# A change to a kernel

A Trainium2 kernel in raw Bass. Each change is traced through the code before it is run; then its result is given, and at the end why.

## The inputs

From the reference program:

~~~python
D_MODEL = 1024
BATCH = 1
SEQ = 1024
DEPTH = 1
M_WIDTH = D_MODEL // 2
M_HEADS = 4
M_HEAD_DIM = M_WIDTH // M_HEADS
M_CHUNK = 64
M_CONV = 4
N_WIDTH = D_MODEL - M_WIDTH
N_HEADS = 8
N_KV_GROUPS = 2
N_HEAD_DIM = N_WIDTH // N_HEADS
KV_WIDTH = N_KV_GROUPS * N_HEAD_DIM
CMP_BLOCK = 32
CMP_STRIDE = 16
CMP_HIDDEN = 2 * N_HEAD_DIM
SLC_BLOCK = 64
SLC_TOPK = 16
WINDOW = 512
NSA_Q_BLOCK = 32
ROPE_THETA = 10000.0
MOE_GROUPS = 4
EXPERTS_PER_GROUP = 8
N_EXPERTS = MOE_GROUPS * EXPERTS_PER_GROUP
TOP_K_IN_GROUP = 2
EXPERT_FF = D_MODEL // 2
MOE_ROW_BLOCK = 128
RMS_EPS = 1e-6
IN_WIDTHS = (M_WIDTH, M_WIDTH, M_WIDTH, M_WIDTH, M_HEADS, M_HEADS, N_WIDTH, KV_WIDTH, KV_WIDTH, KV_WIDTH, KV_WIDTH, KV_WIDTH, KV_WIDTH, 3 * N_HEADS)
IN_WIDTH = sum(IN_WIDTHS)
kernel_name = 'hybrid_mlstm_nsa_hmoe_block'
~~~

The reference program's inputs, by name, type and shape:

~~~text
x: float32 [1, 1024, 1024]
c: float32 [1, 1024]
positions: int32 [1, 1024]
ada_w: float32 [1, 1024, 6144]
ada_b: float32 [1, 6144]
norm_mix_pre: float32 [1, 1024]
norm_mix_post: float32 [1, 1024]
norm_ffn_pre: float32 [1, 1024]
norm_ffn_post: float32 [1, 1024]
w_in: float32 [1, 1024, 3360]
mlstm_conv_w: float32 [1, 4, 1024]
mlstm_gate_b: float32 [1, 8]
mlstm_head_norm: float32 [1, 512]
cmp_pe_k: float32 [1, 32, 64]
cmp_w1_k: float32 [1, 2048, 128]
cmp_w2_k: float32 [1, 128, 64]
cmp_pe_v: float32 [1, 32, 64]
cmp_w1_v: float32 [1, 2048, 128]
cmp_w2_v: float32 [1, 128, 64]
w_out: float32 [1, 1024, 1024]
router_grp_w: float32 [1, 1024, 4]
router_grp_b: float32 [1, 4]
router_exp_w: float32 [1, 1024, 32]
router_exp_b: float32 [1, 32]
expert_w1: float32 [1, 32, 1024, 512]
expert_w3: float32 [1, 32, 1024, 512]
expert_w2: float32 [1, 32, 512, 1024]
~~~

## The kernel

This version passes the check below. Parts that the changes do not touch are left out, as marked.

~~~python
from contextlib import ExitStack
import numpy as np
import concourse.bass as bass
from concourse import mybir
F32 = mybir.dt.float32
I32 = mybir.dt.int32
BF16 = mybir.dt.bfloat16
ALU = mybir.AluOpType
ACT = mybir.ActivationFunctionType
AX = mybir.AxisListType
P = 128
S = D = 1024
NT = S // P
KT = D // P
CH = S // 512
HD = 64
NH = 8
MH = 4
MW = 512
NEG = -1e30
# ... lines 21 to 27 stand in the diff
HT = 0
COS, SIN = 8192, 9216
CONV = 10240
MKT = 12294
V1 = MKT + 4096
# ... lines 33 to 41 left out
MH_SCALE = float(np.float32(P ** -0.5))
TWO_PI = 2 * np.pi
PI2_MID = float(np.round((TWO_PI - 6.28125) * 2 ** 21) / 2 ** 21)
# ... lines 45 to 48 left out
SLOT = [0, 4096, 8192, QT, QT + 4096, MQT, YM, MKT, MKT + 4096, MKT + 8192]
NS = 10
ORDER = [0, 27, 1, 28, 2, 29, 14, 7, 3, 30, 15, 8, 16, 17, 4, 9, 18, 19, 10, 20, 5, 21, 11, 22, 23, 12, 6, 24, 25, 13, 26, 31]
CAP_STEPS = (7, 14, 27)
def rows_of(place):
    return P - 32 * sum(place >= c for c in CAP_STEPS)
def parts_of(rows):
    return {P: (P,), 96: (64, 32), 64: (64,), 32: (32,)}[rows]
STEP_ROWS = [rows_of(place) for place in ORDER]
# ... lines 58 to 62 left out
USES = weight_uses()
EARLY = [(n, q) for q in range(NE) if ORDER[q] < 3 for n in (1, 3, 2)]
LOADS = EARLY + [u for u in USES if u not in EARLY]
# ... lines 66 to 70 left out
OVER_SLOT = [[SLOT_OF[USES[len(LOADS) - NS + 3 * s + j]] for j in range(3)] for s in range(2)]
OVER_FILLS = [[16 * fills[j] for j in slots] for slots in OVER_SLOT]
STORES = [0, 0]
for rows in STEP_ROWS:
    STORES.append(STORES[-2] + sum({P: 32, 64: 32, 32: 64}[width] for width in parts_of(rows)))
LOAD_AT = {item: v for v, item in enumerate(LOADS)}
def job_list():
# ... lines 78 to 89 left out
    jobs += [("S", 0), ("kr", 0)]
    for c in range(NT):
        jobs += [("mo", c)]
        jobs += [("S", c + 1)] * (c + 1 < NT) + [("kr", c + 1)] * (c + 2 < NT) + [("num", c, p) for p in range(2)]
# ... lines 94 to 97 left out
        before = [("xT2", t - 1, 0), ("xT2", t - 1, 1)] if t else []
# ... lines 99 to 124 left out
def build(nc, d, out):
    JOB = job_list()
    ITEMS = ring_items(d)
    with ExitStack() as ctx:
        def sem(name):
            return ctx.enter_context(nc.semaphore(name))
        arena = ctx.enter_context(nc.sbuf_tensor("arena", [P, WORDS], F32))
        ps = ctx.enter_context(nc.psum_tensor("ps", [P, 8, 512], F32))
        def view(at, *shape, parts=P):
            n = int(np.prod(shape))
            v = arena[0:parts, at:at + n]
            if len(shape) == 2:
                v = v.rearrange("p (a b) -> p a b", b=shape[1])
            if len(shape) == 3:
                v = v.rearrange("p (a b c) -> p a b c", b=shape[1], c=shape[2])
            return v
        small = [SMALL]
        def tiny(*shape, parts=P, dt=F32):
            at = small[0]
            small[0] += int(np.prod(shape))
            assert small[0] <= WORDS
            v = view(at, *shape, parts=parts)
            return v if dt is F32 else v.bitcast(dt)
# ... lines 148 to 168 left out
        at = [RING0]
# ... lines 170 to 195 left out
        gcols = tiny(4, 32)
        a_old = tiny(32)
        k_pair = tiny(2, HD)
        v_pair = tiny(2, HD)
        w2c = tiny(2, HD)
        hbias = tiny(2)
        freq = tiny(2)
        gm_col = tiny(2, KT)
        inv_den, ssq4, rs4, factor = (tiny(2, MH) for _ in range(4))
        eps_col = tiny(1)
        nmax = tiny(8)
        nmax_c = tiny(8)
        sums = tiny(2, 3, 8)
        rsum = tiny(3, 8)
        hop = tiny(2, parts=32)
        hop2 = tiny(3, parts=32)
        hop4 = tiny(8, 2, parts=4)
        hop5 = tiny(8, 2, parts=4)
        gm32 = tiny(1, parts=32)
        vec = view(V1 + 2048, P, parts=124)
        hid = [view(KCT + 1040 * a, 2, 64) for a in range(2)]
        pos_i, pos_f, ang, turns = view(MKT, S).bitcast(I32), view(MKT + S, S), view(MKT + 2 * S, S), view(MKT + 3 * S, S)
        d_hop = nc.dram_tensor("d_hop", (32, 2), F32).ap()
        d_hop2 = nc.dram_tensor("d_hop2", (32, 2), F32).ap()
        d_nmx = nc.dram_tensor("d_nmx", (32, P), F32).ap()
        d_old = nc.dram_tensor("d_old", (32, 1), F32).ap()
# ... lines 222 to 247 left out
        probs = {"s": [[view(S * (4 * g + h), S) for h in range(4)] for g in range(2)],
                 "w": [[view(MKT + 640 * (4 * g + h), 640) for h in range(4)] for g in range(2)]}
        probs_c = view(KCT, 4, 2, HD)
        probs_T = [[view(MKT + 5120 + 512 * (2 * i + g), 512) for g in range(2)] for i in range(2)]
        out_T = [view(MKT + 7168 + 512 * k, 512) for k in range(2)]
        scaled = [view(KCT + 512 + 512 * k, 8, HD) for k in range(2)]
        mask_s, mask_w = view(10240, S), view(10240 + S, 640)
        zero_row = view(KCT + 1792, 256)
        ones_sq = view(MKT + 9472, P)
        lower, ones_b = (view(MKT + 9600 + 64 * i, P // 2).bitcast(BF16) for i in range(2))
        E0 = MKT
# ... lines 259 to 263 left out
        logits = view(MKT + 9728, NT, 36)
        w_router = view(MKT + 10016, KT, 36)
        b_router = view(MKT + 10304, 36)
# ... lines 267 to 273 stand in the diff
        tok_hot = view(RING0 + 2 * NT * P, 2 * NT * NB).bitcast(BF16).rearrange("p (n a b) -> p n a b", a=2, b=NB)
        pair_cmp = view(RING0, NE, NE)
        gm_row, gf_row = view(VV, D), view(VV + D, D)
        diag = [yT[0], yT[1]]
        ys, y_base, rs_y, xs_, rs_x = tiny(2), tiny(1), tiny(1), tiny(1), tiny(2)
        w_shift = view(E0 + 4 * D, KT, 36)
# ... lines 280 to 286 stand in the diff
            v = view(ra[0], *shape)
            ra[0] += int(np.prod(shape))
            assert ra[0] <= RING0 + 8192
            return v if dt is F32 else v.bitcast(dt)
        mg, sg_, ig, m1, i1, m2, i2, e2 = (route(NT) for _ in range(8))
        dg, eqg, ohg = route(NT, 4), route(NT, 4), route(NT, 4)
        lin, eqe, cand, oh1, oh2 = (route(NT, 8) for _ in range(5))
        prod = route(NT, 4, 8)
        hot2 = route(2, NT * NE)
        hot = [hot2[:, k, :].rearrange("p (t g e) -> p t g e", g=4, e=8) for k in range(2)]
        rank, slot, far = (route(NT, NE) for _ in range(3))
        hots = route(NT * NE // 2).bitcast(BF16).rearrange("p (t e) -> p t e", e=NE)
        tile_part = route(NB)
        counts = route(NE, NT)
        picked = view(RING0 + 1024, 2, NT * NE)
        segment, run_sum = view(RING0 + 2944, NE, NT), view(RING0 + 3200, NE, NT)
        key, place, shrink, cap, excess, over, over_inc, base, jump, ones32, own = (route(NE) for _ in range(11))
# ... lines 304 to 311 stand in the diff
        w_down = [view(at_, 4, D) for at_ in SLOT]
        xg = [view(RING0 + D * i, D) for i in range(2)]
        xgT = [view(RING0 + D * (2 + i), KT, P) for i in range(2)]
        yo = [view(RING0 + D * (4 + i), D) for i in range(2)]
# ... lines 316 to 318 left out
        idx_col = [tiny(1, dt=I32) for _ in range(2)]
        sum_g, rs_g = tiny(2), tiny(2)
        assert small[0] <= late_end
        NG = NT
        NACC = 4
# ... lines 324 to 327 left out
        y2 = [view(y_slots[2 + i // 4] + D * (i % 4), D) for i in range(NG)]
        junk_g = view(y_slots[4], D)
# ... lines 330 to 335 stand in the diff
        turn_done, turned_read = [[sem(f"{n}{g}") for g in range(2)] for n in ("turn_done", "turned_read")]
        pv_done, out_copied, heads_done = sem("pv_done"), sem("out_copied"), sem("heads_done")
# ... lines 338 to 346 left out
        idx_ready = [sem(f"idx_ready{i}") for i in range(2)]
        xg_in = [sem(f"xg_in{i}") for i in range(2)]
        xg_turned, xgT_ready = sem("xg_turned"), sem("xgT_ready")
        up_half, up_done, silu_done, hid_done = sem("up_half"), sem("up_done"), sem("silu_done"), sem("hid_done")
# ... lines 351 to 357 stand in the diff
        y_in = [sem(f"y_in{i}") for i in range(NT)]
        g_scaled, g_added, g_sq, g_sqrt, g_done = (sem(n) for n in ("g_scaled", "g_added", "g_sq", "g_sqrt", "g_done"))
# ... lines 360 to 409 left out
        for i, (t, kind, b) in enumerate(steps):
# ... lines 411 to 413 left out
            first = [n for n in now if after and n[0:2] == after[0:2]]
            for n in first:
# ... lines 416 to 418 left out
            for n in now:
                if n not in first:
# ... lines 421 to 461 left out
            def link(ins):
                count[0] += 1
                ins.then_inc(step, 1)
                eng.wait_ge(step, count[0])
# ... lines 466 to 471 left out
        def _(sp):
# ... lines 473 to 497 left out
            with nc.allow_non_contiguous_dma(reason="small gate weights and columns, once"):
                for a, n in enumerate("kv"):
                    src = d["cmp_pe_" + n].rearrange("(j o) d -> o d j", o=2)
                    for o in range(2):
                        sp.dma_start(pairs_kv[a][o * HD:(o + 1) * HD, S:S + 16], src[o]).then_inc(const_in, 16)
            sp.dma_start(w2c[:, 0, :], d["cmp_w2_k"]).then_inc(const_in, 16)
            sp.dma_start(w2c[:, 1, :], d["cmp_w2_v"]).then_inc(const_in, 16)
            sp.dma_start(gate_b, d["mlstm_gate_b"].broadcast_to([P, 8])).then_inc(const_in, 16)
            sp.dma_start(freq, d["rope_cols"]).then_inc(const_in, 16)
            sp.dma_start(pos_i, d["positions"].broadcast_to([P, S])).then_inc(const_in, 16)
# ... lines 508 to 511 left out
            sp.dma_start(bc, d_nmx.rearrange("r l -> (r l)").rearrange("(a n) -> a n", a=1).broadcast_to([P, 32 * P])
                         .rearrange("p (h c l) -> p h c l", h=MH, c=NT)).then_inc(decay_in, 16)
            sp.dma_start(a_old, d_old.rearrange("r a -> a r").broadcast_to([P, 32])).then_inc(decay_in, 16)
# ... lines 515 to 523 left out
            sp.dma_start(b_router[:, 0:4], d["router_grp_b"].broadcast_to([P, 4])).then_inc(const_in, 16)
            sp.dma_start(b_router[:, 4:36], d["router_exp_b"].broadcast_to([P, NE])).then_inc(const_in, 16)
# ... lines 526 to 529 left out
            for b in range(NB):
                r = 0 if b >= NE else rows_of(b)
                if r < P:
                    sp.dma_start(d_y[b * P + r:(b + 1) * P, :].rearrange("p (a n) -> p a n", a=4),
                                 zero_row[r:P, :].unsqueeze(1).broadcast_to([P - r, 4, 256])).then_inc(y_zeroed, 16)
            sp.wait_ge(stage_end["D"], 4)
            def load_weight(j, n, e):
                src = d[f"expert_w{n}"][bass.ds(e, 1)]
                if n == 2:
                    sp.dma_start(w_down[j], src.rearrange("a (k p) n -> p (a k) n", p=P)).then_inc(w_in[j], 16)
                else:
                    sp.dma_start(w_up[j], src.rearrange("a (p k) n -> p (a k) n", p=P)).then_inc(w_in[j], 16)
            def load_static(v):
                n, q = LOADS[v]
                load_weight(SLOT_OF[LOADS[v]], n, ORDER[q])
            def slot_free(use):
# ... lines 546 to 548 left out
                elif n == 3:
                    sp.wait_ge(up_done, q + 1)
                else:
                    sp.wait_ge(down_done, q + 1)
# ... lines 553 to 556 left out
            for t in range(NT):
                sp.wait_ge(x2_done, t + 1)
                to = out[t * P:(t + 1) * P, :] if t < NACC else d_x2[(t - NACC) * P:(t - NACC + 1) * P, :]
                sp.dma_start(to, xt[t % 2]).then_inc(x2_stored[t % 2], 16)
                sp.wait_ge(xn2_done, t + 1)
                sp.dma_start(d_xn[t * P:(t + 1) * P, :], xn2[t % 2]).then_inc(xn_stored[t % 2], 16)
# ... lines 563 to 573 left out
            load_static(7)
            for s in range(2):
                sp.wait_ge(xn_stored[s], 16 * NT // 2)
# ... lines 577 to 583 stand in the diff
                if v >= NS:
# ... lines 585 to 606 stand in the diff
                sp.wait_ge(g_done, t + 1)
                sp.dma_start(out[t * P:(t + 1) * P, :], y1[t]).then_inc(out_stored, 16)
            sp.wait_ge(out_stored, 16 * (NT - NACC))
        @block.gpsimd
        def _(pool):
            link = chain(pool, pool_step)
            link(nc.gpsimd.memset(ident, 0.0))
            link(nc.gpsimd.affine_select(out=ident, in_=ident, compare_op=ALU.not_equal, fill=1.0, base=0,
# ... lines 615 to 619 left out
            nc.gpsimd.affine_select(out=cmask, in_=cmask, compare_op=ALU.is_ge, fill=NEG, base=-31,
# ... lines 621 to 639 left out
            for c in range(NT):
                nc.gpsimd.affine_select(out=bc[:, :, c, :], in_=bc[:, :, c, :], compare_op=ALU.is_ge, fill=NEG, base=0,
# ... lines 642 to 647 left out
            for m in (mask_s[:, S - P:S], mask_w[:, 512:640]):
                nc.gpsimd.affine_select(out=m, in_=m, compare_op=ALU.is_ge, fill=NEG, base=0,
                                        pattern=[[-1, P]], channel_multiplier=1)
            nc.gpsimd.affine_select(out=mask_w[:, 0:P], in_=mask_w[:, 0:P], compare_op=ALU.is_gt, fill=NEG, base=0,
# ... lines 652 to 654 left out
            link(nc.gpsimd.memset(ones_sq, 1.0))
            link(nc.gpsimd.memset(ones_b, 1.0))
            link(nc.gpsimd.memset(lower, 0.0))
# ... lines 658 to 664 stand in the diff
            for e in range(3):
                nc.gpsimd.memset(key_bias[:, e:e + 1], float(1000000 * (3 - e) + NE - 1 - e))
            nc.gpsimd.iota(tile_no, [[0, 2], [1, NT]], base=-2 * NT, channel_multiplier=0, allow_small_or_imprecise_dtypes=True)
# ... lines 668 to 672 left out
            pool.wait_ge(y_zeroed, 16 * (NB - CAP_STEPS[0]))
# ... lines 674 to 677 left out
            def gather_rows(q):
                rows, place = STEP_ROWS[q], ORDER[q]
                if q >= 2:
                    pool.wait_ge(xg_turned, q - 1)
                pool.indirect_dma_start(xg[q % 2][0:rows, :], None, d_xn,
                                        bass.IndirectOffsetOnAxis(ap=row_tok[0:rows, place:place + 1], axis=0),
                                        bounds_check=S - 1, oob_is_err=False).then_inc(xg_in[q % 2], 16)
# ... lines 685 to 704 stand in the diff
                for k, y in enumerate((y1, y2)):
                    pool.indirect_dma_start(y[t], None, d_y,
                                            bass.IndirectOffsetOnAxis(ap=dest[:, k, t:t + 1], axis=0)).then_inc(y_in[t], 16)
# ... lines 708 to 718 left out
        def _(act):
            link = chain(act, act_step)
            was_read(act, "vec")
            nc.scalar.activation(sc_rep, cols[:, 80:88].unsqueeze(2).broadcast_to([P, KT, 32]), ACT.Silu).then_inc(silu_c, 1)
# ... lines 723 to 934 left out
            def gated(q, s, rows):
                act.wait_ge(up_half, q + 1)
                for width in parts_of(rows):
                    if width == P:
                        last = nc.scalar.activation(act1[s], ps[:, 2, :], ACT.Silu)
                    elif width == 64:
                        last = nc.scalar.activation(act1[s][64:128, :], ps[0:64, 2, :], ACT.Silu)
                    else:
                        last = nc.scalar.activation(hid_e[s][64:128, 0:256], ps[0:64, 3, 0:256], ACT.Silu)
# ... lines 944 to 950 stand in the diff
                            act.dma_start(to[64 * n:64 * n + 64, :], yo[s][64 * n:64 * n + 64, :]).then_inc(y_stored[s], 16)
                    elif width == 64:
                        for n in range(2):
                            act.dma_start(to[0:64, 512 * n:512 * n + 512], yo[s][64 * n:64 * n + 64, 0:512]).then_inc(y_stored[s], 16)
                    else:
                        for n in range(4):
                            act.dma_start(to[rows - 32:rows, 256 * n:256 * n + 256], yo[s][32 * n:32 * n + 32, 512:768])\
                               .then_inc(y_stored[s], 16)
            for q in range(NE):
                gated(q, q % 2, STEP_ROWS[q])
# ... lines 961 to 978 stand in the diff
            def scale_first(t):
                act.wait_ge(y_in[t], 32)
# ... lines 981 to 993 left out
        def _(pe):
# ... lines 995 to 1162 left out
            for e in EVENTS:
                if e[0] == "scores":
# ... lines 1165 to 1176 left out
                    else:
                        src = kslT if kind == "s" else kwnT
                        first, n = P * key_blocks(t, kind)[0], key_count(t, kind)
# ... lines 1180 to 1292 left out
            for n in range(2 * NT):
                if n % 4 == 0:
                    pe.wait_ge(slots_hot, n // 4 + 1)
                last = nc.tensor.matmul(b[:, 0:2 * NB], lane_hot[:, n, :], tok_hot[:, n].rearrange("p a b -> p (a b)"),
                                        start=(n == 0), stop=(n == 2 * NT - 1))
            last_of(last)
            end_stage(pe, "E")
            def f_turn(q, s, rows, landed, first=False):
                pe.wait_ge(xg_in[s], 16 * landed)
                if not first:
                    pe.wait_ge(xgT_ready, q)
                for k in range(KT):
                    last = nc.tensor.transpose(turned_at(k, rows), xg[s][0:rows, k::KT], ident[0:rows, 0:rows])
                last.then_inc(xg_turned, 1)
            def f_up(q, s, rows, slots, loaded):
                pe.wait_ge(xgT_ready, q + 1)
                if rows == P:
                    for n in range(2):
                        pe.wait_ge(w_in[slots[n]], loaded[n])
                        for k in range(KT):
                            last = nc.tensor.matmul(ps[:, 2 + n, :], xgT[s][:, k, :], w_up[slots[n]][:, k, :],
                                                    start=(k == 0), stop=(k == KT - 1))
                        last.then_inc((up_half, up_done)[n], 1)
                    return
                for n in range(2):
                    pe.wait_ge(w_in[slots[n]], loaded[n])
                for width in parts_of(rows):
                    lo, span = rows - 32 if width == 32 else 0, 512 * width // 64
                    for k in range(KT):
                        for j in range(P // width):
                            n, at_ = span * j // 512, span * j % 512
                            last = nc.tensor.matmul(ps[width * j:width * j + width, 2 if width == 64 else 3, 0:span],
                                                    xgT[s][:, k, lo:lo + width], w_up[slots[n]][:, k, at_:at_ + span],
                                                    start=(k == 0), stop=(k == KT - 1))
                            if k == KT - 1 and at_ + span == 512 and width == parts_of(rows)[-1]:
                                last.then_inc((up_half, up_done)[n], 1)
            def f_turn_hidden(q, s, rows):
                pe.wait_ge(hid_done, q + 1)
                if rows >= 64:
                    wide = parts_of(rows)[0]
                    for k in range(4):
                        last = nc.tensor.transpose(ps[:, 4 + s, wide * k:wide * k + wide], hid_e[s][0:wide, P * k:P * k + P],
                                                   ident[0:wide, 0:wide])
                if rows % 64:
                    at_ = 4 * (rows - 32)
                    for k in range(2):
                        last = nc.tensor.transpose(ps[:, 4 + s, at_ + 64 * k:at_ + 64 * k + 64], act1[s][0:64, P * k:P * k + P],
                                                   ident[0:64, 0:64])
                last.then_inc(hid_turned, 1)
            def f_down(q, s, rows, slot, loaded, first=False):
                pe.wait_ge(hidT_ready, q + 1)
                pe.wait_ge(w_in[slot], loaded)
                if not first:
                    pe.wait_ge(yo_ready, q)
                for width in parts_of(rows):
                    for k in range(4):
                        if width == 32:
                            at_ = 4 * (rows - 32) + 64 * (k % 2) + 32 * (k // 2)
                        else:
                            at_ = width * k
                        span = min(512, D * width // P)
                        for j in range(D // span):
                            if width == P:
                                dst = ps[:, 6 + j, :]
                            else:
                                dst = ps[width * j:width * j + width, 6 if width == 64 else 7, 0:span]
                            last = nc.tensor.matmul(dst, hid_T[s][:, at_:at_ + width], w_down[slot][:, k, span * j:span * j + span],
                                                    start=(k == 0), stop=(k == 3))
                last.then_inc(down_done, 1)
            def place_of(n, q):
                return SLOT_OF[(n, q)], FILLS[(n, q)]
            def static_up(q):
                places = [place_of(n, q) for n in (1, 3)]
                f_up(q, q % 2, STEP_ROWS[q], [j for j, _ in places], [w for _, w in places])
            def static_down(q):
                slot, loaded = place_of(2, q)
                f_down(q, q % 2, STEP_ROWS[q], slot, loaded, q == 0)
            f_turn(0, 0, STEP_ROWS[0], 1, True)
            for q in range(NE):
                static_up(q)
                if q + 1 < NE:
                    f_turn(q + 1, (q + 1) % 2, STEP_ROWS[q + 1], (q + 1) // 2 + 1)
                if q:
                    static_down(q - 1)
# ... lines 1377 to 1395 stand in the diff
            link = chain(dve, dve_step)
            V = nc.vector
# ... lines 1398 to 1410 left out
            def sum_modulation(i):
# ... lines 1412 to 1415 left out
                w, to = ring[ring_slot[it]], ada_sum[i // 4][:, i % 4, :]
                link(V.tensor_scalar(to, w[:, 0, :], sc_col[:, 0:1], None, ALU.mult))
                for k in range(1, KT):
                    ins = V.scalar_tensor_tensor(to, w[:, k, :], sc_col[:, k:k + 1], to, ALU.mult, ALU.add)
# ... lines 1420 to 1427 left out
            V.tensor_reduce(one_of_32, ident[:, 0::32], AX.X, ALU.add).then_inc(one_ready, 1)
# ... lines 1429 to 1444 left out
            for n, (dst, turn, back) in enumerate(((sin, 0.0, 0.0), (cos, 0.25, float(np.pi / 2)))):
                link(V.tensor_scalar(turns, ang, 1.0 / TWO_PI, turn, ALU.mult, ALU.add))
                link(V.tensor_scalar(turns, turns, ROUND, None, ALU.add))
                link(V.tensor_scalar(turns, turns, ROUND, None, ALU.subtract))
# ... lines 1449 to 1459 left out
            V.tensor_tensor(gi_cols, g[:, 0:MH, :], gate_b[:, 0:MH].unsqueeze(2).broadcast_to([P, MH, NT]), ALU.add)
            V.tensor_tensor(gf_cols, g[:, MH:2 * MH, :], gate_b[:, MH:2 * MH].unsqueeze(2).broadcast_to([P, MH, NT]),
# ... lines 1462 to 1612 left out
            for e in EVENTS:
                if e[0] == "scores":
# ... lines 1615 to 1617 left out
                    if kind == "c":
# ... lines 1619 to 1624 left out
                        V.tensor_tensor(probs_c.rearrange("p h g n -> p (h g) n"), b,
                                        nmax_c.unsqueeze(2).broadcast_to([P, 8, HD]), ALU.add).then_inc(row_max, 1)
# ... lines 1627 to 1674 left out
            V.tensor_tensor(w_shift, w_router, mod[:, 24:32].unsqueeze(2).broadcast_to([P, KT, 36]), ALU.mult).then_inc(router_scaled, 1)
            dve.wait_ge(router_scaled, 1)
            V.tensor_tensor(w_router, w_router, scale2.unsqueeze(2).broadcast_to([P, KT, 36]), ALU.mult).then_inc(router_scaled, 1)
# ... lines 1678 to 1701 left out
            for t in range(NT):
# ... lines 1703 to 1708 left out
                for n in range(2):
                    half = slice(512 * n, 512 * n + 512)
# ... lines 1711 to 1713 left out
                for n in range(2):
                    half = slice(512 * n, 512 * n + 512)
# ... lines 1716 to 1731 left out
            def over_last(v, n):
                return v.unsqueeze(2).broadcast_to([P, NT, n])
            def first_hot(onehot, index, values, best, eq, scratch, n, io, iom):
                link(V.tensor_reduce(best, values, AX.X, ALU.max))
                link(V.tensor_tensor(eq, values, over_last(best, n), ALU.is_equal))
                link(V.scalar_tensor_tensor(scratch, eq, -64.0, io.unsqueeze(1).broadcast_to([P, NT, n]), ALU.mult, ALU.add))
                link(V.tensor_reduce(index, scratch, AX.X, ALU.min))
                link(V.tensor_tensor(onehot, iom.unsqueeze(1).broadcast_to([P, NT, n]), over_last(index, n), ALU.is_equal))
            first_hot(ohg, ig, lg, mg, eqg, dg, 4, iota4, iota4m)
            link(V.tensor_tensor(dg, lg, over_last(mg, 4), ALU.subtract))
            link(V.tensor_tensor(prod, le, ohg.unsqueeze(3).broadcast_to([P, NT, 4, 8]), ALU.mult))
            link(V.tensor_reduce(lin, prod.rearrange("p t g e -> p t e g"), AX.X, ALU.add))
# ... lines 1744 to 1746 left out
            V.tensor_tensor(e2, m2, m1, ALU.subtract).then_inc(exp_args, 1)
            for k, oh in enumerate((oh1, oh2)):
                link(V.tensor_tensor(hot[k], ohg.unsqueeze(3).broadcast_to([P, NT, 4, 8]),
                                     oh.unsqueeze(2).broadcast_to([P, NT, 4, 8]), ALU.mult))
# ... lines 1751 to 1753 left out
            link(V.tensor_reduce(sg_, dg, AX.X, ALU.add))
# ... lines 1755 to 1767 left out
            link(V.scalar_tensor_tensor(key, total_, float(NE), key_bias, ALU.mult, ALU.add))
            link(V.tensor_tensor(pair_cmp, key.unsqueeze(2).broadcast_to([P, NE, NE]), key.unsqueeze(1).broadcast_to([P, NE, NE]),
                                 ALU.is_lt))
            link(V.tensor_reduce(place, pair_cmp, AX.X, ALU.add))
            link(V.tensor_scalar(shrink, place, float(CAP_STEPS[0]), None, ALU.is_ge))
            link(V.scalar_tensor_tensor(shrink, place, float(CAP_STEPS[1]), shrink, ALU.is_ge, ALU.add))
# ... lines 1774 to 1787 stand in the diff
            link(V.tensor_tensor(slot, rank, row(base), ALU.add))
            link(V.tensor_tensor(slot, slot, far, ALU.add))
            link(V.tensor_tensor(picked, hot2, slot.rearrange("p t e -> p (t e)").unsqueeze(1).broadcast_to([P, 2, NT * NE]), ALU.mult))
            link(V.tensor_reduce(dest_f.rearrange("p k t -> p (k t)"), picked.rearrange("p k (t e) -> p (k t) e", e=NE), AX.X, ALU.add))
            link(V.tensor_copy(dest, dest_f))
            link(V.tensor_single_scalar(lane_i, dest, P - 1, ALU.bitwise_and))
            link(V.tensor_single_scalar(blk_i, dest, 7, ALU.logical_shift_right))
# ... lines 1795 to 1797 left out
            link(V.tensor_tensor(tok_hot[:, :, 1, :], iota_b.unsqueeze(1).broadcast_to([P, 2 * NT, NB]),
                                 blk_n.unsqueeze(2).broadcast_to([P, 2 * NT, NB]), ALU.is_equal))
            V.tensor_tensor(tok_hot[:, :, 0, :], tok_hot[:, :, 1, :], tile_no.unsqueeze(2).broadcast_to([P, 2 * NT, NB]),
                            ALU.mult).then_inc(toks_hot, 1)
            dve.wait_ge(toks_hot, 1)
            V.tensor_scalar(tok_hot[:, :, 1, :], tok_hot[:, :, 1, :], pos_id, None, ALU.mult).then_inc(toks_hot, 1)
            for n in range(0, 2 * NT, 4):
                V.tensor_tensor(lane_hot[:, n:n + 4, :], iota128.unsqueeze(1).broadcast_to([P, 4, P]),
                                lane_n[:, n:n + 4].unsqueeze(2).broadcast_to([P, 4, P]), ALU.is_equal).then_inc(slots_hot, 1)
            link(V.scalar_tensor_tensor(own, place, pos_id, iota32, ALU.is_equal, ALU.mult))
            link(V.tensor_reduce(own_sum, own, AX.X, ALU.add))
            V.tensor_copy(expert_at, own_sum)
            b = ready(dve, "table")
# ... lines 1811 to 1823 stand in the diff
                    dve.wait_ge(up_done, q - 1)
                for k in range(KT):
                    last = V.tensor_scalar(xgT[s][:, k, 0:rows], turned_at(k, rows), scale_f[:, k:k + 1], shift_f[:, k:k + 1], ALU.mult, ALU.add)
                last.then_inc(xgT_ready, 1)
            def hidden(q, s, rows):
                dve.wait_ge(silu_done, q + 1)
                dve.wait_ge(up_done, q + 1)
                for width in parts_of(rows):
                    if width == P:
                        last = V.tensor_tensor(hid_e[s], act1[s], ps[:, 3, :], ALU.mult)
                    elif width == 64:
                        last = V.tensor_tensor(hid_e[s][0:64, :], act1[s][64:128, :], ps[64:128, 2, :], ALU.mult)
                    else:
                        last = V.tensor_tensor(act1[s][0:64, 0:256], hid_e[s][64:128, 0:256], ps[64:128, 3, 0:256], ALU.mult)
                last.then_inc(hid_done, 1)
            def hidden_turned(q, s, rows, first=False):
                dve.wait_ge(hid_turned, q + 1)
                if not first:
                    dve.wait_ge(down_done, q - 1)
                V.tensor_copy(hid_T[s][:, 0:4 * rows], ps[:, 4 + s, 0:4 * rows]).then_inc(hidT_ready, 1)
            def result(q, s, rows, stored):
                dve.wait_ge(down_done, q + 1)
                if stored is not None:
                    dve.wait_ge(y_stored[s], stored)
                lo, hi = {P: (0, D), 96: (0, 768), 64: (0, 512), 32: (512, 768)}[rows]
                V.tensor_copy(yo[s][:, lo:hi], ps[:, 6:8, :].rearrange("p a b -> p (a b)")[:, lo:hi]).then_inc(yo_ready, 1)
            def static_result(q):
                result(q, q % 2, STEP_ROWS[q], STORES[q] if q >= 2 else None)
            dve.wait_ge(mod_hop, 64)
            f_turned(0, 0, STEP_ROWS[0], True)
            for q in range(NE):
                hidden(q, q % 2, STEP_ROWS[q])
                if q + 1 < NE:
                    f_turned(q + 1, (q + 1) % 2, STEP_ROWS[q + 1], q + 1 < 2)
                if q:
                    static_result(q - 1)
# ... lines 1860 to 1876 stand in the diff
                dve.wait_ge(g_scaled, t + 1)
                a = y1[t]
# ... lines 1879 to 1892 left out
def kernel(**inputs):
# ... lines 1894 to 1904 left out
    d = {n: nc.dram_tensor(n, a.shape, mybir.dt.from_np(a.dtype), kind="ExternalInput").ap() for n, a in arrays.items()}
    out = nc.dram_tensor("out", (S, D), F32, kind="ExternalOutput").ap()
    build(nc, d, out)
    r = run_bass_kernel_spmd(nc, [arrays], core_ids=[0])
    return r.results[0]["out"].reshape(1, *(S, D))
~~~

## The check

Each version is built for the chip and then run in the instruction-level simulator with its race detector on. The run must end, and the outputs must be finite and agree with the reference within bounds. A version can fail by a data race, a semaphore race, a deadlock, NaN or inf, wrong values, a read of memory that it has not written, or a refusal by the build. The simulator fills memory that was never written with NaN and refuses most reads of bytes that still belong to an earlier tile.

## Change 1, to the kernel above

~~~diff
--- before.py
+++ after.py
@@ -21,7 +21,7 @@
 EPS = 1e-6
 NCMP = 63
 NE = 32
-NOV = 24
+PER = 24
 NB = 56
 FF = 512
 OFF = dict(mq=0, mk=512, mv=1024, mo=1536, mi=2048, nq=2056, kc=2568, kwn=3080, ng=3336)
@@ -267,7 +267,6 @@
         iota_b, iota128 = view(MKT + 10604, NB), view(MKT + 10476, P)
         iota32, iota8, iota4 = view(MKT + 10388, NE), view(MKT + 10420, 8), view(MKT + 10428, 4)
         iota8m, iota4m = view(MKT + 10432, 8), view(MKT + 10440, 4)
-        iota_o = view(MKT + 10340, NOV)
         tile_no = view(MKT + 10460, 2 * NT)
         key_bias, pos_id = view(MKT + 10664, NE), view(MKT + 10700, 1)
         lane_hot = view(RING0, NT * P).bitcast(BF16).rearrange("p (n l) -> p n l", l=P)
@@ -280,7 +279,8 @@
         gates2 = tiny(2, NT)
         dest = tiny(2, NT, dt=I32)
         row_tok = tiny(NB, dt=I32)
-        block_tab = tiny(32, parts=1, dt=I32)
+        block_tab = tiny(4 * PER, parts=1, dt=I32)
+        block_expert, n_over = tiny(1, dt=I32), tiny(1, dt=I32)
         expert_at = tiny(1, dt=I32)
         ra = [RING0 + 3456]
         def route(*shape, dt=F32):
@@ -304,8 +304,7 @@
         over_i = route(NE, dt=I32)
         dest_f = route(2, NT)
         own_sum = route(1)
-        ov_cmp = route(NOV, NE)
-        tabf = route(32)
+        ov_cmp, ov_sum = route(NE), route(1)
         lane_i, blk_i = route(2, NT, dt=I32), route(2, NT, dt=I32)
         lane_f, blk_f = route(2, NT), route(2, NT)
         w_up = [view(at_, KT, FF) for at_ in SLOT]
@@ -330,6 +329,7 @@
         d_x2 = nc.dram_tensor("d_x2", (S - NACC * P, D), F32).ap()
         scale_f, shift_f = view(QT + 8192, KT), view(QT + 8200, KT)
         d_mod = nc.dram_tensor("d_mod", (2, D), F32).ap()
+        d_expert = nc.dram_tensor("d_expert", (4 * PER, 1), I32).ap()
         d_xn = nc.dram_tensor("d_xn", (S, D), F32).ap()
         d_y = nc.dram_tensor("d_y", (NB * P, D), F32).ap()
         scores_ready, row_max, probs_ready = sem("scores_ready"), sem("row_max"), sem("probs_ready")
@@ -351,7 +351,7 @@
         hid_turned, hidT_ready = sem("hid_turned"), sem("hidT_ready")
         down_done, yo_ready = sem("down_done"), sem("yo_ready")
         y_stored = [sem(f"y_stored{i}") for i in range(2)]
-        table_ready = sem("table_ready")
+        table_ready, table_in = sem("table_ready"), sem("table_in")
         mod_hop = sem("mod_hop")
         stage_f, y_zeroed = sem("stage_f"), sem("y_zeroed")
         idx_seen, store_seen = sem("idx_seen"), sem("store_seen")
@@ -577,7 +577,11 @@
             load_static(8)
             sp.wait_ge(stage_end["E"], 4)
             sp.wait_ge(table_ready, 1)
+            sp.dma_start(d_expert, block_expert[0:4 * PER, :]).then_inc(table_in, 16)
             for v in range(NS - 1, len(LOADS)):
+                if v == 50:
+                    sp.wait_ge(table_in, 16)
+                    sp.dma_start(block_tab, d_expert.rearrange("p a -> a p")).then_inc(table_in, 16)
                 n, q = LOADS[v]
                 place = ORDER[q]
                 e = sp.value_load(expert_at[place:place + 1, 0:1], min_val=0, max_val=NE - 1)
@@ -585,22 +589,23 @@
                     slot_free(USES[v - NS])
                 load_weight(SLOT_OF[LOADS[v]], n, e)
             def load_over(i, s):
-                e = sp.value_load(block_tab[0:1, bass.ds(2 * i + s, 1)], min_val=0, max_val=NE - 1)
-                sp.wait_ge(down_done, 2 * i + NE - 3 + s)
+                q = PER * i + NE + s
+                e = sp.value_load(block_tab[0:1, bass.ds(PER * i + s, 1)], min_val=0, max_val=NE - 1)
+                sp.wait_ge(down_done, q - 3)
                 sp.sem_inc(idx_seen, 1)
-                sp.wait_ge(up_done, 2 * i + NE - 1 + s)
+                sp.wait_ge(up_done, q - 1)
                 sp.sem_inc(idx_seen, 1)
-                load_weight(OVER_SLOT[s][0], 1, e)
-                load_weight(OVER_SLOT[s][1], 3, e)
-                sp.wait_ge(down_done, 2 * i + NE - 1 + s)
+                load_weight(OVER_SLOT[s % 2][0], 1, e)
+                load_weight(OVER_SLOT[s % 2][1], 3, e)
+                sp.wait_ge(down_done, q - 1)
                 sp.sem_inc(idx_seen, 1)
-                load_weight(OVER_SLOT[s][2], 2, e)
-            sp_blocks = sp.value_load(block_tab[0:1, 28:29], min_val=NE, max_val=NB)
-            with sp.Fori(0, (NB - NE) // 2) as i:
-                with sp.If(2 * i + NE < sp_blocks):
-                    load_over(i, 0)
-                    with sp.If(2 * i + NE + 1 < sp_blocks):
-                        load_over(i, 1)
+                load_weight(OVER_SLOT[s % 2][2], 2, e)
+            sp.wait_ge(table_in, 32)
+            sp_over = sp.value_load(n_over[0:1, :], min_val=0, max_val=4 * PER)
+            with sp.Fori(0, 4) as i, ExitStack() as rest:
+                for s in range(PER):
+                    rest.enter_context(sp.If(PER * i + s < sp_over))
+                    load_over(i, s)
             sp.wait_ge(up_done, NE)
             sp.dma_start(x2_back, d_x2.rearrange("(t p) n -> p t n", p=P)).then_inc(x2_in, 16)
             for t in range(NACC, NT):
@@ -658,7 +663,7 @@
             link(nc.gpsimd.affine_select(out=lower, in_=lower, compare_op=ALU.is_gt, fill=-1.0, base=0,
                                          pattern=[[1, P]], channel_multiplier=-1))
             for v_, n_, b_ in ((iota32, NE, 0), (iota8, 8, 0), (iota4, 4, 0), (iota8m, 8, -64), (iota4m, 4, -64),
-                               (iota_o, NOV, 0), (iota_b, NB, 0), (iota128, P, 0)):
+                               (iota_b, NB, 0), (iota128, P, 0)):
                 nc.gpsimd.iota(v_, [[1, n_]], base=b_, channel_multiplier=0, allow_small_or_imprecise_dtypes=True)
             nc.gpsimd.iota(pos_id, [[0, 1]], base=0, channel_multiplier=1, allow_small_or_imprecise_dtypes=True)
             link(nc.gpsimd.iota(key_bias, [[-1, NE]], base=NE - 1, channel_multiplier=0, allow_small_or_imprecise_dtypes=True))
@@ -685,20 +690,21 @@
             for q in range(NE):
                 gather_rows(q)
             def gather_over(i, s):
-                pool.wait_ge(xg_turned, 2 * i + NE - 1 + s)
-                nc.gpsimd.tensor_copy(idx_col[s], row_tok[:, bass.ds(2 * i + NE + s, 1)]).then_inc(idx_ready[s], 1)
-                pool.wait_ge(idx_ready[s], i + 1)
+                lanes = slice(32 * (s % 4), 32 * (s % 4) + 32)
+                pool.wait_ge(xg_turned, PER * i + NE - 1 + s)
+                nc.gpsimd.tensor_copy(idx_col[s % 2][0:32, :], row_tok[lanes, bass.ds(PER // 4 * i + NE + s // 4, 1)])\
+                    .then_inc(idx_ready[s % 2], 1)
+                pool.wait_ge(idx_ready[s % 2], PER // 2 * i + s // 2 + 1)
                 pool.sem_inc(idx_seen, 1)
-                pool.indirect_dma_start(xg[s], None, d_xn,
-                                        bass.IndirectOffsetOnAxis(ap=idx_col[s], axis=0),
-                                        bounds_check=S - 1, oob_is_err=False).then_inc(xg_in[s], 16)
+                pool.indirect_dma_start(xg[s % 2][0:32, :], None, d_xn,
+                                        bass.IndirectOffsetOnAxis(ap=idx_col[s % 2][0:32, :], axis=0),
+                                        bounds_check=S - 1, oob_is_err=False).then_inc(xg_in[s % 2], 16)
             pool.wait_ge(table_ready, 1)
-            p_blocks = pool.value_load(block_tab[0:1, 28:29], min_val=NE, max_val=NB)
-            with pool.Fori(0, (NB - NE) // 2) as i:
-                with pool.If(2 * i + NE < p_blocks):
-                    gather_over(i, 0)
-                    with pool.If(2 * i + NE + 1 < p_blocks):
-                        gather_over(i, 1)
+            p_over = pool.value_load(n_over[0:1, :], min_val=0, max_val=4 * PER)
+            with pool.Fori(0, 4) as i, ExitStack() as rest:
+                for s in range(PER):
+                    rest.enter_context(pool.If(PER * i + s < p_over))
+                    gather_over(i, s)
             pool.drain().then_inc(stage_f, 1)
             pool.wait_ge(stage_f, 4)
             def gather_results(t):
@@ -944,7 +950,7 @@
                 last.then_inc(silu_done, 1)
             def store(q, s, rows, place):
                 act.wait_ge(yo_ready, q + 1)
-                to = d_y[bass.ds(P * place, P), :]
+                to = d_y[P * place:P * place + P, :]
                 for width in parts_of(rows):
                     if width == P:
                         for n in range(2):
@@ -961,18 +967,23 @@
                 if q:
                     store(q - 1, (q - 1) % 2, STEP_ROWS[q - 1], ORDER[q - 1])
             store(NE - 1, 1, STEP_ROWS[NE - 1], ORDER[NE - 1])
+            def over_block(i, s):
+                q = PER * i + NE + s
+                gated(q, s % 2, 32)
+                act.wait_ge(yo_ready, q + 1)
+                act.sem_inc(store_seen, 1)
+                to = d_y[bass.ds(32 * PER * i + P * NE + 32 * s, 32), :]
+                for n in range(4):
+                    act.dma_start(to[:, 256 * n:256 * n + 256], yo[s % 2][32 * n:32 * n + 32, 512:768]).then_inc(y_stored[s % 2], 16)
             act.wait_ge(table_ready, 1)
-            a_blocks = act.value_load(block_tab[0:1, 28:29], min_val=NE, max_val=NB)
-            with act.Fori(0, (NB - NE) // 2) as i:
-                with act.If(2 * i + NE < a_blocks):
-                    gated(2 * i + NE, 0, P)
-                    store(2 * i + NE, 0, P, 2 * i + NE)
-                    with act.If(2 * i + NE + 1 < a_blocks):
-                        gated(2 * i + NE + 1, 1, P)
-                        store(2 * i + NE + 1, 1, P, 2 * i + NE + 1)
-            act.wait_ge(y_stored[0], 32 * ((a_blocks + 1) // 2) + STORES[NE] - 16 * NE)
+            a_over = act.value_load(n_over[0:1, :], min_val=0, max_val=4 * PER)
+            with act.Fori(0, 4) as i, ExitStack() as rest:
+                for s in range(PER):
+                    rest.enter_context(act.If(PER * i + s < a_over))
+                    over_block(i, s)
+            act.wait_ge(y_stored[0], 64 * ((a_over + 1) // 2) + STORES[NE])
             act.sem_inc(store_seen, 1)
-            act.wait_ge(y_stored[1], 32 * (a_blocks // 2) + STORES[NE + 1] - 16 * NE)
+            act.wait_ge(y_stored[1], 64 * (a_over // 2) + STORES[NE + 1])
             act.sem_inc(store_seen, 1)
             act.drain().then_inc(stage_f, 1)
             act.wait_ge(stage_f, 4)
@@ -1377,19 +1388,18 @@
                 f_turn_hidden(q, q % 2, STEP_ROWS[q])
             static_down(NE - 1)
             def over_block(i, s):
-                q, slots = 2 * i + NE + s, OVER_SLOT[s]
-                loaded = [16 * i + 16 + n for n in OVER_FILLS[s]]
-                f_turn(q, s, P, i + NE // 2 + 1)
-                f_up(q, s, P, slots[0:2], loaded[0:2])
-                f_turn_hidden(q, s, P)
-                f_down(q, s, P, slots[2], loaded[2])
+                q, slots, nth = PER * i + NE + s, OVER_SLOT[s % 2], PER // 2 * i + s // 2
+                loaded = [16 * nth + 16 + n for n in OVER_FILLS[s % 2]]
+                f_turn(q, s % 2, 32, nth + NE // 2 + 1)
+                f_up(q, s % 2, 32, slots[0:2], loaded[0:2])
+                f_turn_hidden(q, s % 2, 32)
+                f_down(q, s % 2, 32, slots[2], loaded[2])
             pe.wait_ge(table_ready, 1)
-            e_blocks = pe.value_load(block_tab[0:1, 28:29], min_val=NE, max_val=NB)
-            with pe.Fori(0, (NB - NE) // 2) as i:
-                with pe.If(2 * i + NE < e_blocks):
-                    over_block(i, 0)
-                    with pe.If(2 * i + NE + 1 < e_blocks):
-                        over_block(i, 1)
+            e_over = pe.value_load(n_over[0:1, :], min_val=0, max_val=4 * PER)
+            with pe.Fori(0, 4) as i, ExitStack() as rest:
+                for s in range(PER):
+                    rest.enter_context(pe.If(PER * i + s < e_over))
+                    over_block(i, s)
             pe.drain().then_inc(stage_f, 1)
         @block.vector
         def _(dve):
@@ -1774,14 +1784,14 @@
             link(V.scalar_tensor_tensor(shrink, place, float(CAP_STEPS[2]), shrink, ALU.is_ge, ALU.add))
             link(V.tensor_scalar(cap, shrink, -32.0, float(P), ALU.mult, ALU.add))
             link(V.tensor_tensor(excess, total_, cap, ALU.subtract))
-            link(V.tensor_scalar(over_i, excess, 0.0, float(P - 1), ALU.max, ALU.add))
-            link(V.tensor_single_scalar(over_i, over_i, 7, ALU.logical_shift_right))
-            link(V.tensor_copy(over, over_i))
+            link(V.tensor_scalar(over_i, excess, 0.0, 31.0, ALU.max, ALU.add))
+            link(V.tensor_single_scalar(over_i, over_i, 5, ALU.logical_shift_right))
+            V.tensor_copy(over, over_i)
+            link(V.tensor_scalar(base, place, float(P), None, ALU.mult))
             link(V.tensor_tensor_scan(over_inc, ones32, over, 0.0, ALU.mult, ALU.add))
             link(V.tensor_tensor(jump, over_inc, over, ALU.subtract))
-            link(V.scalar_tensor_tensor(jump, jump, float(NE), place, ALU.add, ALU.subtract))
-            V.scalar_tensor_tensor(jump, jump, float(P), cap, ALU.mult, ALU.subtract)
-            link(V.tensor_scalar(base, place, float(P), None, ALU.mult))
+            link(V.scalar_tensor_tensor(jump, jump, 32.0, base, ALU.mult, ALU.subtract))
+            link(V.scalar_tensor_tensor(jump, jump, float(P * NE), cap, ALU.add, ALU.subtract))
             row = lambda v: v.unsqueeze(1).broadcast_to([P, NT, NE])
             link(V.tensor_tensor(far, rank, row(cap), ALU.is_ge))
             link(V.tensor_tensor(far, far, row(jump), ALU.mult))
@@ -1811,13 +1821,10 @@
             link(V.tensor_scalar(tile_part, b[:, 0:NB], float(P), float(2 * S), ALU.mult, ALU.add))
             read(V.tensor_tensor(row_tok, b[:, NB:2 * NB], tile_part, ALU.add), "table")
             end_stage(dve, "E")
-            one = lambda v, *s: v[0:1, :].unsqueeze(s[0]).broadcast_to([1, NOV, NE])
-            link(V.memset(tabf[0:1, :], 0.0))
-            link(V.tensor_tensor(ov_cmp[0:1], one(over_inc, 1), one(iota_o, 2), ALU.is_le))
-            link(V.tensor_reduce(tabf[0:1, 0:NOV], ov_cmp[0:1], AX.X, ALU.add))
-            link(V.tensor_scalar(tabf[0:1, 0:NOV], tabf[0:1, 0:NOV], float(NE - 1), None, ALU.min))
-            link(V.tensor_scalar(tabf[0:1, 28:29], over_inc[0:1, NE - 1:NE], float(NE), None, ALU.add))
-            V.tensor_copy(block_tab, tabf[0:1, :]).then_inc(table_ready, 1)
+            link(V.tensor_scalar(ov_cmp, over_inc, pos_id, None, ALU.is_le))
+            link(V.tensor_reduce(ov_sum, ov_cmp, AX.X, ALU.add))
+            link(V.tensor_scalar(block_expert, ov_sum, float(NE - 1), None, ALU.min))
+            V.tensor_copy(n_over, over_inc[:, NE - 1:NE]).then_inc(table_ready, 1)
             def f_turned(q, s, rows, first=False):
                 dve.wait_ge(xg_turned, q + 1)
                 if not first:
@@ -1860,17 +1867,16 @@
                 hidden_turned(q, q % 2, STEP_ROWS[q], q < 2)
             static_result(NE - 1)
             def over_block(i, s):
-                q = 2 * i + NE + s
-                f_turned(q, s, P)
-                hidden(q, s, P)
-                hidden_turned(q, s, P)
-                result(q, s, P, 32 * i + STORES[NE + s])
-            v_blocks = dve.value_load(block_tab[0:1, 28:29], min_val=NE, max_val=NB)
-            with dve.Fori(0, (NB - NE) // 2) as i:
-                with dve.If(2 * i + NE < v_blocks):
-                    over_block(i, 0)
-                    with dve.If(2 * i + NE + 1 < v_blocks):
-                        over_block(i, 1)
+                q, nth = PER * i + NE + s, PER // 2 * i + s // 2
+                f_turned(q, s % 2, 32)
+                hidden(q, s % 2, 32)
+                hidden_turned(q, s % 2, 32)
+                result(q, s % 2, 32, 64 * nth + STORES[NE + s % 2])
+            v_over = dve.value_load(n_over[0:1, :], min_val=0, max_val=4 * PER)
+            with dve.Fori(0, 4) as i, ExitStack() as rest:
+                for s in range(PER):
+                    rest.enter_context(dve.If(PER * i + s < v_over))
+                    over_block(i, s)
             dve.drain().then_inc(stage_f, 1)
             dve.wait_ge(stage_f, 4)
             def add_experts(t):
~~~

### Trace

1. The hunks, in order.
 - Constants: `NOV` goes, `PER = 24` arrives.
 - `iota_o` goes.
 - `block_tab` grows from 32 to 96 int32 on one partition. `block_expert` and `n_over` are new, one word each.
 - `ov_cmp` shrinks to `NE`, `ov_sum` is new, `tabf` goes.
 - DRAM `d_expert` (96, 1) and semaphore `table_in` are new.
 - SP stores `block_expert`, reloads it as a row at v = 50, and loops 4 x 24 blocks.
 - Pool loses one iota and gathers 32 rows per overflow block.
 - ACT gets `over_block` with 32-row stores and new final counts.
 - PE and DVE get 32-row `over_block`s.
 - DVE changes the slot arithmetic and the table.

2. Slot arithmetic. `over_i` is (max(excess, 0) + 31) >> 5, the ceiling of excess/32. `jump` starts as prefix = `over_inc - over`. It becomes 32*prefix - base, then + 4096 - cap. For a far row, slot = rank + base + jump = 4096 + 32*prefix + (rank - cap). Example: place 30, cap 32, rank 40, prefix 5 gives 4096 + 160 + 8 = 4264, that is overflow block 5, row 8. Correct.

3. `V.tensor_copy(over, over_i)` has no link. Can the scan read `over` too early? The next instruction is the linked `base` on the same engine, and the scan follows its wait. The Trainium skill's PSUM page calls the VectorE queue strict FIFO, and its VectorE page says one intervening DVE op or a semaphore removes the stale read; both stand here. `base` is written before `jump` reads it, and its own link waits. Closed.

4. Capacity. There are 2 x 1024 assignments in total. With k overflowing experts, each has a cap of at least 32, so the sum of ceilings is below (2048 - 32k)/32 + k = 64. `max_val=4 * PER` is 96, so it holds. The last row of the loop is 768*3 + 4096 + 32*23 + 32 = 7168 = NB*P. In bounds.

5. The table. `ov_cmp = over_inc <= pos_id` on partition p, summed, is the number of experts finished at block p, hence the expert of block p. Past the end it is 32, cut to 31 by `ALU.min`. Is `over_inc` valid on all partitions? `jump` used it on all of them, through `far`. The three instructions are linked. `n_over` has `table_ready` on its own instruction, after those links.

6. Is `pos_id` still alive there? It stands at MKT + 10700, inside the slot at MKT + 8192. `load_static(7)` and `(8)` precede the E wait, and v = 9 onward comes after `sp.wait_ge(table_ready, 1)`. The removed `iota_o` at MKT + 10340 lay in the same slot and was read at the same point. `SLOT_OF` is left out, but the lifetime required is the same. Does a RING0 buffer overwrite `over_inc`? The route area begins at RING0 + 3456. `xg` ends at RING0 + 2048. `xgT` ends below `over_inc`; `yo` is written by DVE after `down_done` and `act1` by ACT after `up_half`, and both need `xgT_ready`. Closed.

7. The DRAM hop. `sp.dma_start(d_expert, block_expert[0:96])` follows the `table_ready` wait and raises `table_in` to 16. At v = 50 (range 9 to 95, so reached once) SP waits 16, then loads `block_tab`, reaching 32. `sp.wait_ge(table_in, 32)` precedes the first `value_load(block_tab...)`. The skill's DMA page requires such a wait for the full count between dependent DMAs. Only one DMA of that semaphore is in flight at a time. Both sides name 96 elements. Other engines read only `n_over`. DVE reads `n_over` after many waits on PE work that follows its own later instructions.

8. SP weights. For i = 0, s = 0, q = 32: waits are 29, 31, 31, equal to the old ones. For s = 2, q = 34: `up_done >= 33` means block 32 has finished reading its up weights before the same slots are refilled. `down_done >= 33` means block 32's down is done. For i = 3, s = 23, q = 127, waits 124, 126, 126. PE waits `16 * nth + 16 + n`: nth = 0 for s = 0, 1; 1 for s = 2; 47 for the last. Each slot gets one fill per nth, so the counts agree.

9. Pool. For s = 5, i = 1: block 29, column 6 + 32 + 1 = 39, lanes 32 to 63. Direct: 4096 + 928 = 5024 = 39*128 + 32. Equal. The last column is 18 + 32 + 5 = 55, inside NB = 56. `idx_ready[s % 2]` reaches 12i + s//2 + 1, one increment per block of that parity. May the copy overwrite `idx_col` while a gather reads it? `xg_turned >= q - 1` means turn q - 2 finished, and that turn waited for its gather. The same wait frees `xg`.

10. The copy shifts partitions (row_tok at 32, 64 or 96 to `idx_col` at 0). Is it legal on Pool? Both operands are SBUF int32 with 32 partitions starting on quadrant boundaries. The GPSIMD page describes cores working on their own 16 partitions. The Trainium skill does not say whether a shifted copy is refused. Only a residual risk remains. The wait on `idx_ready` orders the write with the gather.

11. PE at rows = 32. `xg_in` is 16*(nth + 17): 16 static fills per parity, then one each. `f_up` takes width 32, lo 0, span 256. j = 0, 1 are the gate halves and j = 1 increments `up_half`; j = 2, 3 go to the other quadrants, ending in `up_done`. ACT reads `ps[0:64, 3]` while PE may write partitions 64 to 127 of bank 3. Is that a collision? The PSUM page says different quadrants of a bank run clean. `f_turn_hidden` takes only `rows % 64`, at_ = 0, and fills 128 columns; `hidden_turned` copies 4*32 = 128. `f_down` writes bank 7, 256 columns; `result` copies 512:768, which is bank 7.

12. Reuse of bank 3: f_up(q) waits `xgT_ready` q + 1, and DVE runs f_turned(q) after hidden(q - 1), which waited `silu_done`. `f_down` waits `yo_ready >= q`. At the border q = 32, DVE has ended with result(31), so the same chain holds. `act1[s][0:64]` is written by hidden(q) after `up_done >= q + 1`, which PE gives after transposing q - 2.

13. Stores. Four DMAs of 16 give 64 per block. For q = 32 `result` waits `STORES[32]`, the even total through step 30; for 34 it waits 64 more. STORES has 34 entries, so index 33 exists. Could block q's own stores satisfy the wait? They need `yo_ready` of q, which follows it. The final ACT waits are 64*ceil(n/2) + STORES[32] and 64*floor(n/2) + STORES[33]; for n = 3 these are 128 and 64 more, correct. Rows never stored were zeroed through `y_zeroed`.

14. Control flow. The 24 nested Ifs close through the inner ExitStack before Fori ends. If n = 30, i = 0 runs all, i = 1 runs s = 0..5, and later rounds skip. All five engines use the same condition, so their counts agree. Register use of 24 nested conditions is a builder matter that the printed lines do not settle.

15. Space. `tiny` grows by 66 words (264 bytes) against `late_end`, whose value is left out. The route area shrinks.

16. No fault was found. The riskiest new access is the shifted copy from `row_tok` into `idx_col`, ordered by `pool.wait_ge(idx_ready[s % 2], PER // 2 * i + s // 2 + 1)` and freed by the `xg_turned` wait. What remains is a build refusal over registers, space or the copy. The forecast is that the version passes.

Verdict before the run: it passes the check (chance of passing: 77 in 100).

### Result

The version failed with a data race.

~~~text
RaceCondition: Serialization hazard (Pool instruction with Q7 core 2 reading SBUF partitions 32-47 then Pool instruction with Q7 core 0 reading SBUF partitions 32-47): the earlier instruction completes at semaphore $208 >= 272 and engine Pool has only waited for $208 >= 256 when the current instruction issues; two Q7 cores both reading, or both writing, the same 16 SBUF partitions at the same time can corrupt data and hang the Pool engine (seen on trn2 hardware). Make the Pool engine wait for the earlier instruction's completion before it issues the current one.
Earlier instruction:
I-2752 :  PL DMACopy out=[dt.float32@arena_set+24614:[[53200, 32], [1, 1024]]] in=[dt.float32@d_xn_set:[[1024, 1024], [1, 1024]], dt.int32@arena_set+51656:[[53200, 32], [1, 1]], R[Pool_val_1023_2750]] queue=qPoolDynamic mode=Copy oob_is_err=False cce_op=AluOpType.bypass single_packet=False ant_dge_precooked=False  update:S[xg_in0]+=16
Current instruction:
I-2760 :  PL TensorCopy out=[dt.int32@arena_set+51657:[[53200, 32], [1, 1]]] in=[dt.int32@arena_set:R[Pool_tmp_2765][[53200, 32], [1, 1]]]  update:S[idx_ready1]++1
~~~

## Trying a fix

The earlier instruction is block 32's gather, which raises `xg_in0` to 16*17 = 272. The message charges its core 2 with partitions 32-47, although its index operand names 32 partitions. The current one is block 33's copy into `idx_col[1]`: `lanes` starts at 32, and cores count from that start, so core 0 reads 32-47. That copy waits `xg_turned >= 32`, which covers gathers through 31: 256 on `xg_in0`. The `idx_ready` wait covers the previous copy only. The changed `row_tok[lanes, ...]` read set it off; the old copy began at partition 0. Each copy needs gather q - 1 complete. Waiting for turn q - 1 supplies that through PE's `xg_in` wait, for both parities and across rounds, without another semaphore count. No other printed Pool compute operand has shifted partitions.

~~~diff
--- before.py
+++ after.py
@@ -692,5 +692,5 @@
             def gather_over(i, s):
                 lanes = slice(32 * (s % 4), 32 * (s % 4) + 32)
-                pool.wait_ge(xg_turned, PER * i + NE - 1 + s)
+                pool.wait_ge(xg_turned, PER * i + NE + s)
                 nc.gpsimd.tensor_copy(idx_col[s % 2][0:32, :], row_tok[lanes, bass.ds(PER // 4 * i + NE + s // 4, 1)])\
                     .then_inc(idx_ready[s % 2], 1)
~~~

Block 33's copy now waits for turn 32, whose PE wait saw `xg_in0 >= 272`; later blocks repeat this for each parity. Turn q - 1 needs only earlier blocks, never gather q, so no cycle arises. Block 32 waits for static turn 31, which always happens. Counts and space stay unchanged. What remains is a second fault hidden by this one, in the 32-row stores, weight refills or nested conditions; that outweighs the risk of this edit. Chance of passing: 76 in 100.

The patched version passed the check.

The run confirms that the wait for turn q - 1 cures the hazard in the simulator; the patched version was not run on a chip. It adds more order than needed: gather q can no longer overlap turn q - 1. "Each copy needs gather q - 1 complete" is too wide: where s % 4 is 0, `lanes` starts at 0, so each core reads the partitions in the copy that are its own in gather q - 1.

## Why change 1 failed

The rule comes from the message: two Q7 cores must not both read, or both write, the same 16 partitions at once. In the printed lines, every Pool compute operand began at partition 0 before the change, so every core stayed on its own 16.

The hazard of two cores on the same 16 partitions is real on trn2, so a chip may be at risk too. The GPSIMD page gives descriptor generation to a pair of cores and the DMA page draws them as cores 0-1, unlike the message. Harm from this exact pair was not run.

The trace in hindsight. Step 10 went wrong. It had the right instruction, asked only whether the shifted copy is legal, and closed with "The wait on `idx_ready` orders the write with the gather". That wait orders a copy with its own block's gather, not with the previous block's. It also recalled that the cores work "on their own 16 partitions" without asking which core serves partition 32 once the operand starts there.

Step 9 had the needed count: `xg_turned >= q - 1` means turn q - 2 finished. It used this only for reuse of `idx_col` and `xg`, and did not ask whether gather q - 1 may still be running. The patched version moves exactly this count on by one.

Step 16 then named this same copy as the riskiest access and relied on the two waits that miss the earlier gather. The counts in step 9 hold.

To carry over. When the start partition of a Pool compute operand changes, recount which Q7 core touches which 16 partitions. Then check that Pool has waited, directly or through another engine, for the completion of each earlier Pool instruction, software-generated DMAs included, in which a different core also reads, or also writes, those partitions. A read of what a different core wrote needs the same wait.
